# A change to a kernel

A Trainium2 kernel in raw Bass. Each change is traced through the code before it is run; then its result is given, and at the end why.

## The inputs

From the reference program:

~~~python
D_MODEL = 1024
BATCH = 1
SEQ = 512
DEPTH = 1
GDN_HEADS = 8
GDN_DK = 128
GDN_DV = 128
GDN_CONV = 4
CHUNK = 64
SC_WIDTH = D_MODEL
SC_CONV = 3
D_FF_RAW = (8 * D_MODEL + 2) // 3
D_FF = (D_FF_RAW + 255) // 256 * 256
EPS = 1e-6
N_MOD = 6
QK_W = GDN_HEADS * GDN_DK
V_W = GDN_HEADS * GDN_DV
QKV_W = 2 * QK_W + V_W
Q_OFF = 0
K_OFF = Q_OFF + QK_W
V_OFF = K_OFF + QK_W
Z_OFF = V_OFF + V_W
A_OFF = Z_OFF + V_W
BETA_OFF = A_OFF + GDN_HEADS
SCB_OFF = BETA_OFF + GDN_HEADS
SCC_OFF = SCB_OFF + SC_WIDTH
SCX_OFF = SCC_OFF + SC_WIDTH
GA_OFF = SCX_OFF + SC_WIDTH
GB_OFF = GA_OFF + D_MODEL
IN_COLS = GB_OFF + D_MODEL
DEPTH_2 = 2
N_MIXERS = 4
NORM_EPS = 1e-6
ROPE_THETA = 10000.0
HEAD_DIM = 64
NEG_INF = -1e30
POOL_WINDOWS = (2, 4, 8, 16)
POOL_GROUP = D_MODEL // len(POOL_WINDOWS)
DIFF_HEADS = D_MODEL // (2 * HEAD_DIM)
DIFF_SUBLN_EPS = 1e-5
Q_BLOCK = 128
LRU_WIDTH = D_MODEL
LRU_BLOCKS = D_MODEL // HEAD_DIM
LRU_BLOCK_DIM = LRU_WIDTH // LRU_BLOCKS
LRU_CONV = 4
def setup_inputs(seed=0):
    out = dict(first_inputs(seed))
    for name, value in second_inputs(seed + 1).items():
        if name != "x":
            out[name + "_2"] = value
    return out
def setup_inputs(seed=0):
    import zlib
    import numpy as np
    out = dict(_drawn_inputs(seed))
    spreads = {}
    factors = {'norm1_w': 6.455,
     'gdn_norm_w': 64.0,
     'norm2_w': 64.0,
     'diff_lam_q1_2': 4.619,
     'diff_lam_k1_2': 3.298,
     'diff_lam_k2_2': 2.911,
     'ffn_conv_b_2': 4.737,
     'gdn_a_log': 3.138}
    for name, (base, spread) in spreads.items():
        noise = np.random.default_rng([zlib.crc32(name.encode()), seed]).standard_normal(out[name].shape)
        drawn = base * np.exp(spread * noise) if base else spread * noise
        out[name] = jnp.asarray(drawn.astype(out[name].dtype))
    for name, factor in factors.items():
        out[name] = (out[name] * factor).astype(out[name].dtype)
    return out
~~~

## The kernel

This version passes the check below. Parts that the changes do not touch are left out, as marked.

~~~python
from contextlib import ExitStack
import numpy as np
import concourse.bass as bass
from concourse import mybir
F32, F32R, I32 = mybir.dt.float32, mybir.dt.float32r, mybir.dt.int32
ALU = mybir.AluOpType
ACT = mybir.ActivationFunctionType
AX_X = mybir.AxisListType.X
MULT, ADD, SUB = ALU.mult, ALU.add, ALU.subtract
P = 128
T = 512
D = 1024
KD = D // P
NC = T // P
H = 8
FF = 2816
KF = FF // P
UPS = KF // 2
RING = 4
WINDOWS = (2, 4, 8, 16)
# ... lines 21 to 31 left out
V_BADA, V_BADAF, V_N1, V_N2, V_NF, V_C, V_MIX, V_PSC, V_FIN = 0, 48, 64, 72, 80, 88, 96, 112, 120
V_CONV, V_SCONV, V_GNW, V_SUB = 128, 224, 248, 249
V_FCW = (256, 384)
V_FCB, V_FFN = 322, 366
PACK_ROWS = (128, 122, 126, 66)
C_ID, C_ONE, C_LOW, C_L1, C_UP, C_COL = 0, P, 2 * P, 3 * P, 4 * P, 5 * P
C_FREQ, C_SIGN, C_MEAN, C_INVD, C_ZERO = C_COL, C_COL + 1, C_COL + 2, C_COL + 3, C_COL + 4
# ... lines 39 to 43 left out
S_MS, S_RSTD, S_KSQ, S_KSS, S_KN = 8, 12, 16, 20, 24
# ... lines 45 to 47 left out
S_MAX, S_NEG, S_SUM, S_REC, S_L = 16, 20, 24, 28, 32
# ... lines 49 to 77 left out
    half = WINDOWS[g] // 2
# ... lines 79 to 83 left out
        self.before = n0 + step * i
        self.loads = n0 // 2 + (step // 2) * i
    def ahead(self):
        return Tile(self.n0 + RING, self.step, self.i)
# ... lines 88 to 90 left out
    def tile(self, t, i):
        return Tile(self.tile0 + t, self.tiles, i) if self.times > 1 else Tile(self.tile0 + t)
    def out(self, j, i):
        b = self.banks[j]
        loop = self.banks.count(b) * i if self.times > 1 else 0
        return b, self.base[b] + self.banks[:j].count(b) + loop
# ... lines 97 to 101 left out
        self.tiles, self.outs = 0, [0] * 8
    def stage(self, tiles, banks, times=1):
        s = Stage(self.tiles, tiles, tuple(self.outs), tuple(banks), times)
        self.tiles += tiles * times
        for b in range(8):
            self.outs[b] += s.banks.count(b) * times
        return s
# ... lines 109 to 126 left out
HEAD_FILL.update(kb_rows=2, x_pairs=3, o_sums=2, o_norm_rows=2)
LAST_FILL = {name: 1 for name in ["kv_tokens", "g_rows", "kk_qk", "kb_rows"] + [f"y{_n}" for _n in range(LEVELS)]}
LAST_FILL.update(x_pairs=2, o_sums=2, o_norm_rows=2)
# ... lines 130 to 142 left out
def block_kernel(nc, a, out):
    stream = Stream()
# ... lines 145 to 147 left out
    LAST = stream.stage(4, [0, 1] * 2)
    GATE_B = stream.stage(4, [0, 1] * 2, 2)
    GATE = stream.stage(8, [0, 1] * 4, 2)
# ... lines 151 to 160 stand in the diff
    ATT_WO = stream.stage(1, [0, 1] * 4)
    UP.append(stream.stage(4, [0, 1, 5, 6], UPS))
    DOWN.append(stream.stage(12, [0, 1] * 2, 2))
    N_TILES = stream.tiles
    N_MIX, N_FFN, N_OUT1, N_FFN0, N_ATT, N_FFN1, N_OUT2 = range(7)
# ... lines 166 to 172 stand in the diff
        return KD * SCALED_NORMS.index(r)
    AB_LINKS = 26
    Z_BANK = {(0, 0): 4, (1, 0): 7, (2, 0): 5, (3, 0): 6, (0, 1): 0, (1, 1): 1, (2, 1): 4, (3, 1): 7}
    ctx = ExitStack()
    with ctx:
        place = [(nc.sbuf_base + 63) // 64 * 64]
        def sb(name, shape, dt=F32, at=None):
            size = int(np.prod(shape[1:])) * 4
            off = place[0] if at is None else at
            if at is None:
                place[0] += size
            assert off + size <= nc.sbuf_usable_end, (name, off + size, nc.sbuf_usable_end)
            return nc.alloc_sbuf_tensor_at(name, list(shape), dt, offset=off)
        raw = sb("raw", [P, 2, KD, P])
# ... lines 187 to 192 stand in the diff
        masks = sb("masks", [P, LEVELS, P])
        vec = sb("vec", [P, 4 * P])
# ... lines 195 to 198 left out
        small = sb("small", [P, 80])
        alog = sb("alog", [P, H])
        state = sb("state", [P, P])
# ... lines 202 to 208 stand in the diff
        wide = place[0]
        end = nc.sbuf_usable_end // 64 * 64
        ident, ones = cst[:, C_ID:C_ID + P], cst[:, C_ONE:C_ONE + P]
        one_col = cst[:, C_ONE:C_ONE + 1]
        inv_d_col = cst[:, C_INVD:C_INVD + 1]
# ... lines 214 to 235 left out
        act_hi = sb("act_hi", [P, KF, T], F32R, at=wide)
        act_lo = sb("act_lo", [P, KF, T], F32R, at=wide + 2048 * KF)
# ... lines 238 to 242 left out
        at = {n: sb("at_" + n, [P, T], at=wide + 2048 * j) for j, n in enumerate(names)}
# ... lines 244 to 249 left out
        a_sb = sb("a_sb", [P, 2, T], at=wide + 2048 * 23)
        at_hi = sb("a_t_hi", [P, NC, T], F32R, at=wide + 2048 * 25)
# ... lines 252 to 258 stand in the diff
        def part_z(v, p):
            return v[:, T * p:T * p + T]
        def chunks(v):
            return v.rearrange("p (n c) -> p n c", n=NC)
        def part(v, n):
            return v[:, P * n:P * n + P]
# ... lines 265 to 274 left out
        def col(buf, c):
            return buf[:, c:c + 1] if isinstance(c, int) else buf[:, bass.ds(c, 1)]
# ... lines 277 to 280 left out
        def sem(name):
            return ctx.enter_context(nc.semaphore(name))
        w_landed = [sem("w_landed0"), sem("w_landed1")]
        hi_ready, lo_ready = sem("hi_ready"), sem("lo_ready")
        tile_done = sem("tile_done")
        out_used = {b: sem(f"out_used{b}") for b in (0, 1, 5, 6)}
        cst_in, pack_in, x_in, ab_in = sem("cst_in"), sem("pack_in"), sem("x_in"), sem("ab_in")
        ada_in = [sem(f"ada_in{n}") for n in range(4)]
        bands_in, pos_in, lam_in_s, out_done = sem("bands_in"), sem("pos_in"), sem("lam_in_s"), sem("out_done")
# ... lines 290 to 294 left out
        fsq_act, fsq_add = sem("fsq_act"), sem("fsq_add")
        n_pe, n_dve, n_pool, sq_last = sem("n_pe"), sem("n_dve"), sem("n_pool"), sem("sq_last")
        n_t, n_ht, n_hi, h_ready = sem("n_t"), sem("n_ht"), sem("n_hi"), sem("h_ready")
        g_pe, g_dve, g_act, g_pool = sem("g_pe"), sem("g_dve"), sem("g_act"), sem("g_pool")
        cv_act, cv_dve, sc_dve = sem("cv_act"), sem("cv_dve"), sem("sc_dve")
        ada_land = [sem("ada_land0"), sem("ada_land1")]
        ada_own = sem("ada_own")
        sc_split, mixed, mix_hi, mix_lo = sem("sc_split"), sem("mixed"), sem("mix_hi"), sem("mix_lo")
        f_act, f_dve, f_hi, f_lo = sem("f_act"), sem("f_dve"), sem("f_hi"), sem("f_lo")
        pl_hi, pl_lo, pl_sq, pl_own = sem("pl_hi"), sem("pl_lo"), sem("pl_sq"), sem("pl_own")
        pl_cross, pl_scaled, pl_sums, pl_mean = sem("pl_cross"), sem("pl_scaled"), sem("pl_sums"), sem("pl_mean")
        pl_rstd, pl_shift, shift_out, pl_z = sem("pl_rstd"), sem("pl_shift"), sem("shift_out"), sem("pl_z")
# ... lines 307 to 313 stand in the diff
        w_in, w_ada, w_ada_f = rows(a["w_in"][0]), rows(a["w_ada"][0]), rows(a["w_ada_f"])
        w_gdn, w_sc, w_o = rows(a["w_gdn_proj"][0]), rows(a["w_sc_out"][0]), rows(a["w_o"][0])
# ... lines 316 to 319 left out
        out_t = out[0].rearrange("(n p) d -> p n d", p=P)
# ... lines 321 to 325 left out
        def _(sp):
# ... lines 327 to 372 left out
            sp.wait_ge(tile_done, DOWN[0].tile(9, 1).before + 1)
# ... lines 374 to 387 left out
            with sp.Fori(0, H - 2) as i:
                wo_rows(ATT_H, i, i)
                for t, which in enumerate((1, 0, 2)):
                    load(ATT_H.tile(1 + t, i), cols(w_qkv, i * P + (which * D + 2 * P)))
# ... lines 392 to 400 stand in the diff
            minus_half = small[:, S_HALF:S_HALF + 1].to_broadcast([P, NC])
            done = {"own": 0, "sum": 0}
            def add_square(m):
                if m == 0:
                    nc.gpsimd.tensor_tensor(sq_sum[:], x[:, m], x[:, m], MULT).then_inc(sq_done, 1)
                else:
                    pool.wait_ge(sq_done, done["sum"])
                    nc.gpsimd.tensor_tensor(sq_tmp[:], x[:, m], x[:, m], MULT).then_inc(sq_own, 1)
                    done["own"] += 1
                    pool.wait_ge(sq_own, done["own"])
                    nc.gpsimd.tensor_tensor(sq_sum[:], sq_sum[:], sq_tmp[:], ADD).then_inc(sq_done, 1)
                done["sum"] += 1
# ... lines 413 to 506 left out
        def _(act):
            def split(tile):
                if isinstance(tile.before, int) and tile.before >= N_TILES:
                    return
                act.wait_ge(w_landed[tile.raw], 16 * tile.loads + 16)
                if tile.n0 >= RING:
                    act.wait_ge(tile_done, tile.before - 3)
                nc.scalar.activation(w_hi[:, tile.slot], raw[:, tile.raw], ACT.Copy).then_inc(hi_ready, 1)
            def next_tile(stage, t, i):
                tile = stage.tile(t, i)
                split(tile.ahead())
                act.wait_ge(tile_done, tile.before + 1)
                return stage.out(t, i)
            def weighted(m):
                b, before = DOWN[0].out(m % 4, m // 4)
                act.wait_ge(out_used[b], before + 1)
                nc.scalar.activation(h_hi[:, m], x[:, m], ACT.Copy, scale=col(wsc[:, W_GAIN], m)).then_inc(pl_hi, 1)
                if m >= 3:
                    act.wait_ge(pl_scaled, m - 2)
                nc.scalar.activation(tmp[:, 2 + m % 2] if m else scaled_sq, x[:, m], ACT.Square,
                                     scale=col(wsc[:, 2], m)).then_inc(pl_sq, 1)
            def shifted(m):
                act.wait_ge(n_t, m + 1)
                nc.scalar.activation(x[:, m], tmp[:, 2 + m % 2], ACT.Identity, bias=col(mod, SHF + m)).then_inc(n_ht, 1)
            def shifted_hi(r, shift):
# ... lines 532 to 552 stand in the diff
                return v.rearrange("(r p) -> r p", p=P)
# ... lines 554 to 614 left out
                def ahead(t):
                    split(stage.tile(t, i).ahead())
# ... lines 617 to 702 left out
            def rope_tables():
                act.wait_ge(rp_dve, 8)
                nc.scalar.activation(at["sin"][:], tmp[:, 0], ACT.Sin).then_inc(rp_act, 1)
                nc.scalar.activation(tmp[:, 1], tmp[:, 0], ACT.Abs).then_inc(rp_act, 1)
                act.wait_ge(rp_act, 2)
                nc.scalar.activation(at["cos"][:], tmp[:, 1], ACT.Sin, bias=small[:, S_PI2:S_PI2 + 1], scale=-1.0)\
# ... lines 709 to 737 stand in the diff
            for p in range(2):
                act.wait_ge(pl_shift, p + 1)
                nc.scalar.activation(part_z(shift_z, p), bank(p), ACT.Copy).then_inc(shift_out, 1)
# ... lines 741 to 749 left out
            split(POOLW.tile(0, 0).ahead())
# ... lines 751 to 763 stand in the diff
                act.wait_ge(tile_done, tile.before + 1)
                b, before = stage.out(j, i)
                act.wait_ge(rp_dve, roped(n))
                for q in range(4):
                    swapped = nc.scalar.activation(at["swap"][32 * q:32 * q + 32], ps[32 * (q ^ 1):32 * (q ^ 1) + 32, b, :],
                                                   ACT.Copy)
                swapped.then_inc(rp_act, 1)
# ... lines 771 to 781 stand in the diff
                if m < KD - 1:
                    act.wait_ge(wo_out, (KD - 1) * h + m + 1)
                else:
                    split(tile.ahead())
                    act.wait_ge(tile_done, tile.before + 1)
                act.wait_ge(wo_add, KD * h + m + 1)
                nc.scalar.activation(wo_s[:, m % 4], bank(b), ACT.Copy).then_inc(out_used[b], 1)
            def att_head(stage, i, h, wo, nxt):
                t0, j0 = (1, KD) if wo else (0, 0)
                for q in range(NC):
# ... lines 792 to 796 left out
                    for c in range(2):
                        s = 2 * (q % 2) + c
                        e = nc.scalar.activation(prob[:, q % 2, c], bank(2 + s), ACT.Exp, bias=small[:, S_NEG + s:S_NEG + s + 1],
                                                 scale=0.125, accum_out=small[:, S_SUM + s:S_SUM + s + 1])
# ... lines 801 to 827 left out
            att_head(ATT_7, 0, H - 1, True, False)
# ... lines 829 to 840 stand in the diff
                if isinstance(tile.before, int) and tile.before >= N_TILES:
                    return
                dve.wait_ge(hi_ready, tile.before + 1)
                nc.vector.tensor_tensor(w_lo[:, tile.slot], raw[:, tile.raw], w_hi[:, tile.slot].bitcast(F32), SUB)\
                  .then_inc(lo_ready, 1)
            def next_tile(stage, t, i):
                tile = stage.tile(t, i)
                split(tile.ahead())
                dve.wait_ge(tile_done, tile.before + 1)
                return stage.out(t, i)
            def add_square(r, m):
                base = (KD - 2) * DVE_SUMS.index(r)
# ... lines 853 to 859 stand in the diff
            def token_factor(r, late=None):
                if r != N_MIX:
                    mean_squares(r)
                if late is not None:
                    split(late)
                dve.wait_ge(n_pe, 2 * r + 2)
            def normed_shift(r, scale, shift, late=None):
                token_factor(r, late)
                def lo(m):
                    dve.wait_ge(n_hi, split_base(r) + m + 1)
                    nc.vector.scalar_tensor_tensor(h_lo[:, m], tmp[:, 2 + m % 4], shift(m), h_hi[:, m].bitcast(F32), ADD, SUB)\
                      .then_inc(h_ready, 1)
                for m in range(KD):
                    if m >= 4:
                        dve.wait_ge(h_ready, split_base(r) + m - 3)
                    nc.vector.scalar_tensor_tensor(tmp[:, 2 + m % 4], x[:, m], scale(m), bank(3), MULT, MULT).then_inc(n_ht, 1)
# ... lines 876 to 898 stand in the diff
                dve.wait_ge(pro_pe, m + 1)
# ... lines 900 to 1004 left out
                def ahead(t):
                    split(stage.tile(t, i).ahead())
# ... lines 1007 to 1198 left out
            def rope_tables():
# ... lines 1200 to 1210 left out
                nc.vector.tensor_scalar(ang, ang, 3.1415925, -3.1415925, ALU.min, ALU.max).then_inc(rp_dve, 1)
                dve.wait_ge(rp_act, 1)
# ... lines 1213 to 1219 stand in the diff
                        b, before = next_tile(UP[f], 2 * j, i)
                        if f == 0:
# ... lines 1222 to 1241 stand in the diff
                def down():
                    for n in range(KD):
                        m, i = n % 4, n // 4
                        for c in range(2):
                            split(DOWN[f].tile(3 * m + c, i).ahead())
                        last = DOWN[f].tile(3 * m + 2, i)
                        dve.wait_ge(tile_done, last.before + 1)
                        b, before = DOWN[f].out(m, i)
                        if f == 0:
                            nc.vector.scalar_tensor_tensor(x[:, n], bank(b), col(mod, G2 + n), x[:, n], MULT, ADD)\
                              .then_inc(out_used[b], 1)
# ... lines 1253 to 1258 stand in the diff
                    dve.wait_ge(out_used[b], before + 1)
                    if m:
                        dve.wait_ge(pl_cross, m)
                        nc.vector.scalar_tensor_tensor(cross, x[:, m], col(wsc[:, W_CROSS], m), cross, MULT, ADD).then_inc(pl_cross, 1)
                    else:
                        nc.vector.tensor_scalar(cross, x[:, m], col(wsc[:, W_CROSS], m), None, MULT).then_inc(pl_cross, 1)
                    if m == KD - 1:
                        mean_squares(N_OUT1)
                    weighted_lo(m)
# ... lines 1268 to 1323 left out
            z_out(3, 0)
            for m in range(4, KD):
# ... lines 1326 to 1343 stand in the diff
            nc.vector.tensor_reduce(small[0:1, S_MAX:S_MAX + 2], lam_in[:, :, 0], AX_X, ADD).then_inc(rp_dve, 1)
# ... lines 1345 to 1350 stand in the diff
                dve.wait_ge(rp_act, 2 * n + 5)
                nc.vector.tensor_tensor(at["rot"][:], bank(b), at["cos"][:], MULT).then_inc(out_used[b], 1)
                nc.vector.tensor_tensor(at["swap"][:], at["swap"][:], at["sin"][:], MULT).then_inc(rp_dve, 1)
# ... lines 1354 to 1356 left out
                dve.wait_ge(rp_act, 2 * n + 6)
                nc.vector.tensor_tensor(at[name + "_lo"][:], at["rot"][:], at[name + "_hi"][:].bitcast(F32), SUB)\
# ... lines 1359 to 1365 stand in the diff
                t0, j0 = (1, KD) if wo else (0, 0)
                def own(name):
# ... lines 1368 to 1408 left out
                dve.wait_ge(t_pe, step(ATT_PE, "sums", h))
                nc.vector.tensor_scalar(col4(S_OMS), bank(7)[:, 0:NC], SUBLN_EPS, None, ADD).then_inc(t_dve, 1)
                dve.wait_ge(t_pe, step(ATT_PE, "rows", h))
                nc.vector.tensor_tensor(at["o_n"][:], at["o_s"][:], bank(6), MULT).then_inc(t_dve, 1)
                if nxt:
                    rope_tile(stage, t0 + 1, j0 + 1, i, 2 * h + 3, "q")
# ... lines 1415 to 1439 stand in the diff
                b, before = out
                if not (isinstance(before, int) and before == 0):
                    pe.wait_ge(out_used[b], before)
                return b
            def term(dst, tile, k, hi, lo, first, last):
                nc.tensor.matmul(dst, w_hi[:, tile.slot, k], hi, start=first, stop=False)
                nc.tensor.matmul(dst, w_hi[:, tile.slot, k], lo, start=False, stop=False)
                return nc.tensor.matmul(dst, w_lo[:, tile.slot, k], hi, start=False, stop=last)
            def quarter(stage, t, j, i, q):
# ... lines 1449 to 1452 left out
                for k in (2 * q, 2 * q + 1):
                    last = term(bank(stage.banks[j]), tile, k, h_hi[:, k], h_lo[:, k], k == 0, k == KD - 1)
                if q == 3:
                    last.then_inc(tile_done, 1)
            def product(stage, t, i, hi, lo):
                tile = stage.tile(t, i)
                pe.wait_ge(lo_ready, tile.before + 1)
                b = open_out(stage.out(t, i))
                for k in range(KD):
                    last = term(bank(b), tile, k, hi[:, k], lo[:, k], k == 0, k == KD - 1)
# ... lines 1463 to 1469 stand in the diff
                    pe.wait_ge(lo_ready, tile.before + 1)
                    pairs.append((tile, open_out(stage.out(t, 0))))
                for k in range(together):
                    pe.wait_ge(ready[0], ready[1] + k + 1)
                    for tile, b in pairs:
                        last = term(bank(b), tile, k, hi[:, k], lo[:, k], k == 0, k == KD - 1)
# ... lines 1476 to 1481 stand in the diff
                        last = term(bank(b), tile, k, hi[:, k], lo[:, k], False, k == KD - 1)
                    if together < KD:
                        last.then_inc(tile_done, 1)
# ... lines 1485 to 1488 left out
            def sums(r, between=None):
# ... lines 1490 to 1493 left out
                last = r == N_MIX
# ... lines 1495 to 1498 left out
                if not last:
                    if r in POOL_SUMS:
# ... lines 1501 to 1514 stand in the diff
                for n in range(NC):
                    t = turn(part(bank(m), n), x_tok[:, n, P * m:P * m + P])
# ... lines 1517 to 1645 left out
            product_group([(WO, t) for t in range(3)], h_hi, h_lo, (mix_lo, 0), 5)
# ... lines 1647 to 1669 stand in the diff
                tile = POOLW.tile(p, 0)
                pe.wait_ge(lo_ready, tile.before + 1)
# ... lines 1672 to 1677 left out
                for g in (0, 1):
                    for k in (0, 1):
# ... lines 1680 to 1682 left out
                        last = z_term(dst, tile, g, k, rows_hi, rows_lo)
# ... lines 1684 to 1721 left out
            pe.wait_ge(bands_ready, NC)
            for m in range(KD):
                g = m // 2
                b = open_out(POOLW.out(m, 0))
                pe.wait_ge(z_ready, NC * (m // 4 + 1))
                for n in range(NC):
                    lo, hi = band_span(n, g)
                    last = nc.tensor.matmul(bank(b)[:, lo:hi], part(z_tok[:, n], m), bands[:, n, g, 0:hi - lo],
                                            start=n == 0, stop=n == NC - 1, skip_group_check=True)
# ... lines 1731 to 1740 stand in the diff
            pe.sem_inc(t_pe, 1)
            def projection(stage, i, h, ms):
                tile = stage.tile(0, i)
                if ms[0] == 0:
                    pe.wait_ge(lo_ready, tile.before + 1)
                    pe.wait_ge(t_dve, step(ATT_DVE, "lo", h))
                for m in ms:
                    b = open_out(stage.out(m, i))
                    last = term(bank(b), tile, m, at["ao_hi"][:], at["ao_lo"][:], True, True)
# ... lines 1750 to 1755 left out
            def att_head(stage, i, h, wo, nxt):
                t0, j0 = (1, KD) if wo else (0, 0)
# ... lines 1758 to 1761 left out
                for q in range(NC):
# ... lines 1763 to 1767 left out
                    if wo:
# ... lines 1769 to 1774 stand in the diff
                for q in range(NC):
# ... lines 1776 to 1800 left out
            with pe.Fori(0, H - 2) as i:
                att_head(ATT_H, i, i + 1, True, True)
# ... lines 1803 to 1818 stand in the diff
    from concourse import mybir as _mybir
# ... lines 1820 to 1823 left out
    arrays.update(const_tile=tile, const_masks=masks, const_bands=bands)
# ... lines 1825 to 1830 left out
~~~

## The check

Each version is built for the chip and then run in the instruction-level simulator with its race detector on. The run must end, and the outputs must be finite and agree with the reference within bounds. A version can fail by a data race, a semaphore race, a deadlock, NaN or inf, wrong values, a read of memory that it has not written, or a refusal by the build. The simulator fills memory that was never written with NaN and refuses most reads of bytes that still belong to an earlier tile.

## Change 1, to the kernel above

~~~diff
--- before.py
+++ after.py
@@ -151,10 +151,10 @@
     WO = stream.stage(4, [0, 1, 5, 6], 2)
     UP = [stream.stage(4, [0, 1, 5, 6], UPS)]
     DOWN = [stream.stage(12, [0, 1] * 2, 2)]
-    POOLW = stream.stage(2, [5, 6] * 4)
+    POOLW = stream.stage(2, [5, 6, 0, 1] * 2)
     UP.append(stream.stage(4, [0, 1, 5, 6], UPS))
     DOWN.append(stream.stage(12, [0, 1] * 2, 2))
-    ATT_Q = stream.stage(3, [0, 1, 0])
+    ATT_Q = stream.stage(3, [0, 1, 5])
     ATT_0 = stream.stage(3, [0, 1, 0])
     ATT_H = stream.stage(4, [0, 1] * 4 + [0, 1, 0], H - 2)
     ATT_7 = stream.stage(1, [0, 1] * 4)
@@ -166,7 +166,8 @@
     SPLIT_NORMS = (N_MIX, N_FFN, N_FFN0, N_ATT, N_FFN1)
     POOL_SUMS = (N_MIX, N_FFN, N_OUT1, N_ATT, N_OUT2)
     DVE_SUMS = (N_FFN0, N_FFN1)
-    SCALED_NORMS = (N_MIX, N_FFN, N_OUT1, N_FFN0, N_ATT, N_FFN1, N_OUT2)
+    SCALED_NORMS = (N_MIX, N_FFN, N_OUT1)
+    LATE_NORMS = (N_FFN0, N_ATT, N_FFN1)
     def split_base(r):
         return KD * SPLIT_NORMS.index(r)
     def scaled_base(r):
@@ -187,6 +188,7 @@
         w_hi = sb("w_hi", [P, RING, KD, P], F32R)
         w_lo = sb("w_lo", [P, RING, KD, P], F32R)
         x = sb("x", [P, KD, T])
+        h_hi_at = place[0]
         h_hi = sb("h_hi", [P, KD, T], F32R)
         h_lo = sb("h_lo", [P, KD, T], F32R)
         cst = sb("cst", [P, C_COL + 8])
@@ -202,7 +204,7 @@
         g_tok = sb("g_tok", [P, NC, 16])
         b_tok = sb("b_tok", [P, NC, 16])
         bh_tok = sb("bh_tok", [P, NC, 16])
-        work = place[0]
+        work = place[0] = (place[0] + 63) // 64 * 64
         sq_sum = sb("sq_sum", [P, T])
         sq_tmp = sb("sq_tmp", [P, T])
         tmp = sb("tmp", [P, 6, T])
@@ -252,7 +254,7 @@
         at_lo = sb("a_t_lo", [P, NC, T], F32R, at=wide + 2048 * 29)
         wo_s = sb("wo_s", [P, 4, T], at=wide + 2048 * 33)
         lam_in = masks[0:1, 0:2].rearrange("o c (e d) -> o c e d", e=2)
-        o_tok = sb("o_tok", [P, NC, D], at=wide)
+        o_tok = sb("o_tok", [P, NC, D], at=h_hi_at)
         ps = ctx.enter_context(nc.psum_tensor("ps", [P, 8, T], F32))
         def bank(b):
             return ps[:, b, :]
@@ -307,7 +309,9 @@
         z_ready, bands_ready = sem("z_ready"), sem("bands_ready")
         t_pe, t_dve, t_act, t_pool = sem("t_pe"), sem("t_dve"), sem("t_act"), sem("t_pool")
         rp_pe, rp_act, rp_dve, wo_add = sem("rp_pe"), sem("rp_act"), sem("rp_dve"), sem("wo_add")
-        fin_pe, fin_act = sem("fin_pe"), sem("fin_act")
+        fin_pe, fin_act, fin_x = sem("fin_pe"), sem("fin_act"), sem("fin_x")
+        fin_half, fin_dve, rows_out, rope_rows = sem("fin_half"), sem("fin_dve"), sem("rows_out"), sem("rope_rows")
+        f_gu = sem("f_gu")
         wo_out, pl_out = sem("wo_out"), sem("pl_out")
         def rows(w):
             return w.rearrange("(k p) c -> p k c", p=P)
@@ -392,9 +396,11 @@
             wo_rows(ATT_7, 0, H - 2)
             wo_rows(ATT_WO, 0, H - 1)
             feed_forward(2)
-            for m in range(KD):
-                sp.wait_ge(fin_act, m + 1)
-                sp.dma_start(out_t[:, :, m * P:m * P + P], o_tok[:, :, m * P:m * P + P]).then_inc(out_done, 16)
+            for n in range(NC):
+                for half, ready in enumerate((fin_dve, fin_act)):
+                    cs = slice(T * half, T * half + T)
+                    sp.wait_ge(ready, n + 1)
+                    sp.dma_start(out_t[:, n, cs], o_tok[:, n, cs]).then_inc(out_done, 16)
             sp.wait_ge(out_done, 16 * KD)
         @block.gpsimd
         def _(pool):
@@ -532,21 +538,35 @@
                 for m in range(KD):
                     act.wait_ge(n_ht, scaled_base(r) + m + 1)
                     nc.scalar.activation(h_hi[:, m], tmp[:, 2 + m % 4], ACT.Identity, bias=shift(m)).then_inc(n_hi, 1)
-            def normed_hi(r):
-                for m in range(KD):
-                    act.wait_ge(n_ht, scaled_base(r) + m + 1)
-                    nc.scalar.activation(h_hi[:, m], tmp[:, 2 + m % 4], ACT.Copy).then_inc(n_hi, 1)
+            def unnormed_hi(r, gain, m):
+                nc.scalar.activation(h_hi[:, m], x[:, m], ACT.Copy, scale=col(vec, gain + m)).then_inc(n_hi, 1)
+            def keep_rows(r):
+                act.wait_ge(n_pe, 2 * r + 2)
+                nc.scalar.activation(sq_tmp[:], bank(3), ACT.Copy).then_inc(rows_out, 1)
             def square(r, m):
-                if m >= 4:
-                    act.wait_ge(fsq_add, (KD - 2) * DVE_SUMS.index(r) + max(1, m - 4))
-                nc.scalar.activation(tmp[:, 2 + m % 4], x[:, m], ACT.Square).then_inc(fsq_act, 1)
+                if m >= 6:
+                    act.wait_ge(fsq_add, (KD - 2) * DVE_SUMS.index(r) + 1)
+                nc.scalar.activation(tmp[:, m % 6], x[:, m], ACT.Square).then_inc(fsq_act, 1)
             def square_last(stage):
                 b, before = stage.out(3, 1)
                 act.wait_ge(out_used[b], before + 1)
                 nc.scalar.activation(tmp[:, 5], x[:, KD - 1], ACT.Square).then_inc(sq_last, 1)
-            def output(m):
-                act.wait_ge(fin_pe, m + 1)
-                nc.scalar.activation(o_tok[:, :, P * m:P * m + P], chunks(bank(4 + m % 2)), ACT.Copy).then_inc(fin_act, 1)
+            def final_weighted(m):
+                if m >= 4:
+                    act.wait_ge(fin_pe, m - 3)
+                b, before = DOWN[2].out(m % 4, m // 4)
+                act.wait_ge(out_used[b], before + 1)
+                nc.scalar.activation(tmp[:, m % 4], x[:, m], ACT.Copy, scale=col(vec, V_FIN + m)).then_inc(fin_x, 1)
+            def first_half():
+                act.wait_ge(fin_pe, 4)
+                for n in range(NC):
+                    nc.scalar.activation(o_tok[:, n, 0:T], bank(3 + n), ACT.Copy).then_inc(fin_half, 1)
+            def second_half():
+                act.wait_ge(fin_pe, KD)
+                act.wait_ge(n_pool, N_OUT2 + 1)
+                for n in range(NC):
+                    nc.scalar.activation(o_tok[:, n, T:2 * T], bank(3 + n), ACT.Copy, scale=small[:, S_RSTD + n:S_RSTD + n + 1])\
+                      .then_inc(fin_act, 1)
             act.dma_start(cst[:], a["const_tile"]).then_inc(cst_in, 16)
             act.dma_start(masks[:], a["const_masks"]).then_inc(cst_in, 16)
             def by_tile(v):
@@ -709,29 +729,47 @@
                   .then_inc(rp_act, 1)
             def feed_forward(f):
                 base = 0 if f == 0 else 2 * UPS + 4 * UPS * (f - 1)
+                own = 4 * UPS * (f - 1)
                 with act.Fori(0, UPS) as i:
                     for j in range(2):
-                        b, before = next_tile(UP[f], 2 * j, i)
                         if f == 0:
+                            b, before = next_tile(UP[f], 2 * j, i)
                             nc.scalar.activation(tmp[:, j], bank(b), ACT.Tanh, scale=0.5).then_inc(f_act, 1)
                         else:
-                            nc.scalar.activation(tmp[:, 2 + j], bank(b), ACT.Identity,
+                            split(UP[f].tile(2 * j, i).ahead())
+                            b, before = UP[f].out(2 * j, i)
+                            act.wait_ge(out_used[b], before + 1)
+                            nc.scalar.activation(tmp[:, 2 + j], tmp[:, j], ACT.Identity,
                                                  bias=col(vec, 2 * i + (V_FCB + KF * (f - 1) + j)),
                                                  scale=col(vec, 2 * i + (V_FCW[f - 1] + KF + j))).then_inc(f_act, 1)
-                            act.wait_ge(out_used[b], before + 1)
+                            act.wait_ge(f_dve, 4 * i + (own + 2 * j + 2))
                             nc.scalar.activation(tmp[:, j], tmp[:, 2 + j], ACT.Gelu).then_inc(f_act, 1)
                         split(UP[f].tile(2 * j + 1, i).ahead())
                         b, before = UP[f].out(2 * j + 1, i)
-                        act.wait_ge(out_used[b], before + 1)
+                        if f == 0:
+                            act.wait_ge(out_used[b], before + 1)
+                        else:
+                            act.wait_ge(f_gu, 2 * i + (2 * UPS * (f - 1) + j + 1))
                         nc.scalar.activation(dyn(act_hi, 2 * i + j), tmp[:, 4 + j], ACT.Copy).then_inc(f_hi, 1)
                 if f == 1:
                     rope_tables()
                 for n in range(24):
+                    m = n // 3
                     if n == 23:
                         square_last(DOWN[f])
+                        if f == 1:
+                            unnormed_hi(N_ATT, V_MIX + KD, m)
                     split(DOWN[f].tile(n % 12, n // 12).ahead())
                     if f == 0 and n % 3 == 2:
-                        weighted(n // 3)
+                        weighted(m)
+                    if f == 1 and n % 3 == 2 and m < KD - 1:
+                        b, before = DOWN[f].out(m % 4, m // 4)
+                        act.wait_ge(out_used[b], before + 1)
+                        unnormed_hi(N_ATT, V_MIX + KD, m)
+                    if f == 2 and n % 3 == 2:
+                        final_weighted(m)
+                        if m == 5:
+                            first_half()
             act.wait_ge(mod_ready, 5)
             shifted_hi(N_FFN, lambda m: col(mod, SH2 + m))
             feed_forward(0)
@@ -751,13 +789,14 @@
             for m in range(KD):
                 b, before = POOLW.out(m, 0)
                 act.wait_ge(out_used[b], before + 1)
+                unnormed_hi(N_FFN0, V_FFN, m)
                 square(N_FFN0, m)
             split(POOLW.tile(1, 0).ahead())
-            normed_hi(N_FFN0)
+            keep_rows(N_FFN0)
             feed_forward(1)
-            normed_hi(N_ATT)
             act.wait_ge(rp_dve, 11)
             nc.scalar.activation(small[0:1, S_NEG:S_NEG + 2], small[0:1, S_MAX:S_MAX + 2], ACT.Exp).then_inc(rp_act, 1)
+            keep_rows(N_ATT)
             def rope_tile(stage, t, j, i, n, name):
                 tile = stage.tile(t, i)
                 split(tile.ahead())
@@ -771,11 +810,7 @@
                 act.wait_ge(rp_dve, roped(n) + 2)
                 nc.scalar.activation(at[name][:], at["rot"][:], ACT.Copy).then_inc(rp_act, 1)
             def v_tile(stage, t, j, i):
-                tile = stage.tile(t, i)
-                split(tile.ahead())
-                act.wait_ge(tile_done, tile.before + 1)
-                b, before = stage.out(j, i)
-                nc.scalar.activation(at["v_f"][:], bank(b), ACT.Copy).then_inc(out_used[b], 1)
+                split(stage.tile(t, i).ahead())
             def projection(stage, i, h, m):
                 b, before = stage.out(m, i)
                 tile = stage.tile(0, i)
@@ -829,12 +864,12 @@
             for m in range(KD):
                 b, before = ATT_WO.out(m, 0)
                 act.wait_ge(out_used[b], before + 1)
+                unnormed_hi(N_FFN1, V_FFN + KD, m)
                 square(N_FFN1, m)
             split(ATT_WO.tile(0, 0).ahead())
-            normed_hi(N_FFN1)
+            keep_rows(N_FFN1)
             feed_forward(2)
-            for m in range(KD):
-                output(m)
+            second_half()
         @block.vector
         def _(dve):
             def split(tile):
@@ -853,7 +888,27 @@
                 dve.wait_ge(fsq_act, KD * DVE_SUMS.index(r) + m + 1)
                 if m > 1:
                     dve.wait_ge(fsq_add, base + m - 1)
-                nc.vector.tensor_tensor(sq_sum[:], tmp[:, 2] if m == 1 else sq_sum[:], tmp[:, 2 + m % 4], ADD).then_inc(fsq_add, 1)
+                nc.vector.tensor_tensor(sq_sum[:], tmp[:, 0] if m == 1 else sq_sum[:], tmp[:, m % 6], ADD).then_inc(fsq_add, 1)
+            def unnormed_lo(r, gain, m):
+                dve.wait_ge(n_hi, split_base(r) + m + 1)
+                nc.vector.scalar_tensor_tensor(h_lo[:, m], x[:, m], col(vec, gain + m), h_hi[:, m].bitcast(F32), MULT, SUB)\
+                  .then_inc(h_ready, 1)
+            def unnormed(r, gain, new_x, late):
+                los = 0
+                for m in range(KD):
+                    new_x(m)
+                    if m >= 3 and los < 3:
+                        unnormed_lo(r, gain, los)
+                        los += 1
+                for m in range(los, KD):
+                    unnormed_lo(r, gain, m)
+                    if m == los:
+                        add_square(r, 1)
+                for m in range(2, KD - 1):
+                    add_square(r, m)
+                for tile in late:
+                    split(tile)
+                mean_squares(r)
             def mean_squares(r):
                 dve.wait_ge(n_pe, 2 * r + 1)
                 nc.vector.tensor_scalar(col4(S_MS), bank(2)[:, 0:NC], EPS, None, ADD).then_inc(n_dve, 1)
@@ -876,23 +931,6 @@
                     if m:
                         lo(m - 1)
                 lo(KD - 1)
-            def normed_gain(r, gain, late=None):
-                token_factor(r, late)
-                def lo(m):
-                    dve.wait_ge(n_hi, split_base(r) + m + 1)
-                    nc.vector.tensor_tensor(h_lo[:, m], tmp[:, 2 + m % 4], h_hi[:, m].bitcast(F32), SUB).then_inc(h_ready, 1)
-                for m in range(KD):
-                    if m >= 4:
-                        if r == N_OUT2:
-                            dve.wait_ge(fin_pe, m - 3)
-                        else:
-                            dve.wait_ge(h_ready, split_base(r) + m - 3)
-                    nc.vector.scalar_tensor_tensor(tmp[:, 2 + m % 4], x[:, m], vec[:, gain + m:gain + m + 1], bank(3), MULT, MULT)\
-                      .then_inc(n_ht, 1)
-                    if r in SPLIT_NORMS and m:
-                        lo(m - 1)
-                if r in SPLIT_NORMS:
-                    lo(KD - 1)
             nc.vector.memset(raw[:], 0.0).then_inc(pro_dve, 1)
             nc.vector.memset(small[:], 0.0).then_inc(pro_dve, 1)
             for m in range(0, KD, 2):
@@ -1213,7 +1251,7 @@
                 nc.vector.tensor_scalar(at["sin"][:], at["sin"][:], cst[:, C_SIGN:C_SIGN + 1], None, MULT).then_inc(rp_dve, 1)
             def feed_forward(f):
                 base = 0 if f == 0 else 2 * UPS + 4 * UPS * (f - 1)
-                own = 2 * UPS * (f - 1)
+                own = 4 * UPS * (f - 1)
                 with dve.Fori(0, UPS) as i:
                     for j in range(2):
                         g, u, gu = tmp[:, 2 + j], 2 * j + 1, tmp[:, 4 + j]
@@ -1222,20 +1260,25 @@
                             dve.wait_ge(f_act, 2 * i + j + 1)
                             nc.vector.scalar_tensor_tensor(g, tmp[:, j], 1.0, bank(b), ADD, MULT).then_inc(out_used[b], 1)
                         else:
+                            gs = tmp[:, j]
+                            nc.vector.tensor_tensor(gs, bank(b), sq_tmp[:], MULT).then_inc(out_used[b], 1)
+                            dve.wait_ge(out_used[b], before + 1)
                             dve.wait_ge(f_act, 4 * i + (base + 2 * j + 1))
-                            nc.vector.scalar_tensor_tensor(g[:, 1:T], bank(b)[:, 0:T - 1], col(vec, 2 * i + (V_FCW[f - 1] + j)),
+                            nc.vector.scalar_tensor_tensor(g[:, 1:T], gs[:, 0:T - 1], col(vec, 2 * i + (V_FCW[f - 1] + j)),
                                                            g[:, 1:T], MULT, ADD).then_inc(f_dve, 1)
-                            dve.wait_ge(f_dve, 2 * i + (own + j + 1))
-                            nc.vector.scalar_tensor_tensor(g[:, 0:T - 1], bank(b)[:, 1:T],
+                            dve.wait_ge(f_dve, 4 * i + (own + 2 * j + 1))
+                            nc.vector.scalar_tensor_tensor(g[:, 0:T - 1], gs[:, 1:T],
                                                            col(vec, 2 * i + (V_FCW[f - 1] + 2 * KF + j)),
-                                                           g[:, 0:T - 1], MULT, ADD).then_inc(out_used[b], 1)
+                                                           g[:, 0:T - 1], MULT, ADD).then_inc(f_dve, 1)
                         bu, before_u = next_tile(UP[f], u, i)
                         if f == 0:
                             dve.wait_ge(out_used[b], before + 1)
                             nc.vector.scalar_tensor_tensor(gu, g, 0.5, bank(bu), MULT, MULT).then_inc(out_used[bu], 1)
                         else:
+                            nc.vector.tensor_tensor(gu, bank(bu), sq_tmp[:], MULT).then_inc(out_used[bu], 1)
+                            dve.wait_ge(out_used[bu], before_u + 1)
                             dve.wait_ge(f_act, 4 * i + (base + 2 * j + 2))
-                            nc.vector.tensor_tensor(gu, tmp[:, j], bank(bu), MULT).then_inc(out_used[bu], 1)
+                            nc.vector.tensor_tensor(gu, tmp[:, j], gu, MULT).then_inc(f_gu, 1)
                         dve.wait_ge(f_hi, 2 * i + (KF * f + j + 1))
                         nc.vector.tensor_tensor(dyn(act_lo, 2 * i + j), gu, dyn(act_hi, 2 * i + j).bitcast(F32), SUB)\
                           .then_inc(f_lo, 1)
@@ -1253,6 +1296,9 @@
                             weighted(n, b, before)
                         else:
                             nc.vector.tensor_tensor(x[:, n], x[:, n], bank(b), ADD).then_inc(out_used[b], 1)
+                        if f == 1:
+                            dve.wait_ge(out_used[b], before + 1)
+                            unnormed_lo(N_ATT, V_MIX + KD, n)
                         if n < KD - 1:
                             split(last.ahead())
                 def weighted(m, b, before):
@@ -1326,18 +1372,17 @@
                 outer(m)
                 z_out(m - 4, 1)
             split(POOLW.tile(0, 0).ahead())
-            for m in range(KD):
+            def pooled_in(m):
                 b, before = POOLW.out(m, 0)
                 dve.wait_ge(pl_out, m + 1)
                 dve.wait_ge(n_ht, scaled_base(N_OUT1) + m + 1)
                 nc.vector.scalar_tensor_tensor(x[:, m], bank(b), vec[:, V_PSC + m:V_PSC + m + 1], x[:, m], MULT, ADD)\
                   .then_inc(out_used[b], 1)
-                if m >= 3:
-                    add_square(N_FFN0, m - 2)
-            add_square(N_FFN0, KD - 2)
-            normed_gain(N_FFN0, V_FFN, POOLW.tile(1, 0).ahead())
+            unnormed(N_FFN0, V_FFN, pooled_in, (POOLW.tile(1, 0).ahead(),))
+            dve.wait_ge(rows_out, 1)
             feed_forward(1)
-            normed_gain(N_ATT, V_MIX + KD, DOWN[1].tile(11, 1).ahead())
+            split(DOWN[1].tile(11, 1).ahead())
+            mean_squares(N_ATT)
             dve.wait_ge(lam_in_s, 64)
             nc.vector.tensor_tensor(lam_in[:, :, 0], lam_in[:, :, 0], lam_in[:, :, 1], MULT).then_inc(rp_dve, 1)
             dve.wait_ge(rp_dve, 10)
@@ -1345,6 +1390,15 @@
             dve.wait_ge(rp_act, 4)
             nc.vector.scalar_tensor_tensor(small[0:1, S_SUM:S_SUM + 1], small[0:1, S_NEG:S_NEG + 1], LAM_INIT,
                                            small[0:1, S_NEG + 1:S_NEG + 2], ADD, SUB).then_inc(rp_dve, 1)
+            dve.wait_ge(n_pe, 2 * N_ATT + 2)
+            for name in ("cos", "sin"):
+                nc.vector.tensor_tensor(at[name][:], at[name][:], bank(3), MULT).then_inc(rope_rows, 1)
+            dve.wait_ge(rope_rows, 2)
+            def v_tile(stage, t, j, i):
+                split(stage.tile(t, i).ahead())
+                b, before = stage.out(j, i)
+                dve.wait_ge(tile_done, stage.tile(t, i).before + 1)
+                nc.vector.tensor_tensor(at["v_f"][:], bank(b), sq_tmp[:], MULT).then_inc(out_used[b], 1)
             def rope_tile(stage, t, j, i, n, name):
                 split(stage.tile(t, i).ahead())
                 b, before = stage.out(j, i)
@@ -1359,7 +1413,8 @@
                   .then_inc(rp_dve, 1)
             rope_tile(ATT_Q, 0, 0, 0, 0, "k")
             rope_tile(ATT_Q, 1, 1, 0, 1, "q")
-            split(ATT_Q.tile(2, 0).ahead())
+            dve.wait_ge(rows_out, 2)
+            v_tile(ATT_Q, 2, 2, 0)
             dve.wait_ge(rp_pe, 2)
             nc.vector.tensor_copy(small[:, S_LAM:S_LAM + 1], bank(7)[:, 0:1]).then_inc(t_dve, 1)
             def att_head(stage, i, h, wo, nxt):
@@ -1415,25 +1470,28 @@
                 dve.wait_ge(t_act, step(ATT_ACT, "hi", h))
                 nc.vector.tensor_tensor(at["ao_lo"][:], at["o_n"][:], at["ao_hi"][:].bitcast(F32), SUB).then_inc(t_dve, 1)
                 if nxt:
-                    split(stage.tile(t0 + 2, i).ahead())
+                    v_tile(stage, t0 + 2, j0 + 2, i)
             att_head(ATT_0, 0, 0, False, True)
             with dve.Fori(0, H - 2) as i:
                 att_head(ATT_H, i, i + 1, True, True)
             att_head(ATT_7, 0, H - 1, True, False)
             dve.wait_ge(wo_add, KD * (H - 1) + 4)
-            for m in range(KD):
+            def attended_in(m):
                 b, before = ATT_WO.out(m, 0)
                 if m < KD - 1:
                     dve.wait_ge(wo_out, (KD - 1) * (H - 1) + m + 1)
                 else:
                     dve.wait_ge(tile_done, ATT_WO.tile(0, 0).before + 1)
                 nc.vector.tensor_tensor(x[:, m], x[:, m], bank(b), ADD).then_inc(out_used[b], 1)
-                if m >= 3:
-                    add_square(N_FFN1, m - 2)
-            add_square(N_FFN1, KD - 2)
-            normed_gain(N_FFN1, V_FFN + KD, ATT_WO.tile(0, 0).ahead())
+            unnormed(N_FFN1, V_FFN + KD, attended_in, (ATT_WO.tile(0, 0).ahead(),))
+            dve.wait_ge(rows_out, 3)
             feed_forward(2)
-            normed_gain(N_OUT2, V_FIN)
+            mean_squares(N_OUT2)
+            dve.wait_ge(n_pool, N_OUT2 + 1)
+            dve.wait_ge(fin_half, NC)
+            for n in range(NC):
+                nc.vector.tensor_scalar(o_tok[:, n, 0:T], o_tok[:, n, 0:T], small[:, S_RSTD + n:S_RSTD + n + 1], None, MULT)\
+                  .then_inc(fin_dve, 1)
         @block.tensor
         def _(pe):
             def open_out(out):
@@ -1463,7 +1521,7 @@
                 last.then_inc(tile_done, 1)
             def turn(dst, src, n_rows=P):
                 return nc.tensor.transpose(dst, src, ident[0:n_rows, 0:n_rows])
-            def product_group(outs, hi, lo, ready, together=KD):
+            def product_group(outs, hi, lo, ready, together=KD, between=None):
                 pairs = []
                 for stage, t in outs:
                     tile = stage.tile(t, 0)
@@ -1476,6 +1534,8 @@
                         if k == KD - 1:
                             last.then_inc(tile_done, 1)
                 for n, (tile, b) in enumerate(pairs):
+                    if between is not None and n < 2:
+                        between(n)
                     for k in range(together, KD):
                         if n == 0:
                             pe.wait_ge(ready[0], ready[1] + k + 1)
@@ -1501,14 +1561,19 @@
                         pe.wait_ge(sq_last, POOL_SUMS.index(r))
                     else:
                         pe.wait_ge(fsq_act, KD * (DVE_SUMS.index(r) + 1))
+                    last_sq = tmp[:, 5 if r in POOL_SUMS else (KD - 1) % 6]
                     for n in range(NC):
-                        s = nc.tensor.matmul(bank(2)[:, n:n + 1], part(tmp[:, 5], n), inv_d_col, start=False, stop=True, skip_group_check=True)
+                        s = nc.tensor.matmul(bank(2)[:, n:n + 1], part(last_sq, n), inv_d_col, start=False, stop=True, skip_group_check=True)
                 s.then_inc(n_pe, 1)
             def norm(r):
                 if r != N_MIX:
                     sums(r)
+                rows(r)
+            def rows(r):
                 pe.wait_ge(n_pool, r + 1)
                 rows_of(3, S_RSTD).then_inc(n_pe, 1)
+            def late_norm(r):
+                return lambda n: rows(r) if n else sums(r)
             pe.wait_ge(x_in, 16)
             pe.wait_ge(cst_in, 32)
             for m in range(KD):
@@ -1647,23 +1712,39 @@
             for n in range(3, KD):
                 product(WO, n % 4, n // 4, h_hi, h_lo)
             def feed_forward(f, r):
-                product_group([(UP[f], t) for t in range(3)], h_hi, h_lo, (h_ready, split_base(r)), 5)
+                product_group([(UP[f], t) for t in range(3)], h_hi, h_lo, (h_ready, split_base(r)), 5,
+                              late_norm(r) if r in LATE_NORMS else None)
                 product(UP[f], 3, 0, h_hi, h_lo)
                 rest = UP[f].after_first()
                 with pe.Fori(0, UPS - 1) as i:
                     for t in range(4):
                         product(rest, t, i, h_hi, h_lo)
-                with pe.Fori(0, 2) as i:
-                    for m in range(4):
-                        b = open_out(DOWN[f].out(m, i))
-                        for c in range(3):
-                            tile = DOWN[f].tile(3 * m + c, i)
-                            pe.wait_ge(lo_ready, tile.before + 1)
-                            pe.wait_ge(f_lo, KF * f + min(KD * (c + 1), KF))
-                            for k in range(min(KD, KF - KD * c)):
-                                n = KD * c + k
-                                last = term(bank(b), tile, k, act_hi[:, n], act_lo[:, n], n == 0, n == KF - 1)
-                            last.then_inc(tile_done, 1)
+                def down(m, i):
+                    b = open_out(DOWN[f].out(m, i))
+                    for c in range(3):
+                        tile = DOWN[f].tile(3 * m + c, i)
+                        pe.wait_ge(lo_ready, tile.before + 1)
+                        pe.wait_ge(f_lo, KF * f + min(KD * (c + 1), KF))
+                        for k in range(min(KD, KF - KD * c)):
+                            n = KD * c + k
+                            last = term(bank(b), tile, k, act_hi[:, n], act_lo[:, n], n == 0, n == KF - 1)
+                        last.then_inc(tile_done, 1)
+                if f < 2:
+                    with pe.Fori(0, 2) as i:
+                        for m in range(4):
+                            down(m, i)
+                else:
+                    for n in range(KD):
+                        down(n % 4, n // 4)
+                        if n:
+                            final_turn(n - 1)
+            def final_turn(m):
+                pe.wait_ge(fin_x, m + 1)
+                if m == 4:
+                    pe.wait_ge(fin_half, NC)
+                for n in range(NC):
+                    t = turn(part(bank(3 + n), m % 4), part(tmp[:, m % 4], n))
+                t.then_inc(fin_pe, 1)
             norm(N_FFN)
             feed_forward(0, N_FFN)
             def shift_products(p):
@@ -1731,10 +1812,8 @@
                 last.then_inc(pl_out, 1)
             pe.wait_ge(rp_dve, 1)
             nc.tensor.matmul(bank(4), ones[32:33, :], pos_f[32:33, :], start=True, stop=True).then_inc(rp_pe, 1)
-            norm(N_FFN0)
             feed_forward(1, N_FFN0)
-            norm(N_ATT)
-            product_group(((ATT_Q, 0), (ATT_Q, 1)), h_hi, h_lo, (h_ready, split_base(N_ATT)))
+            product_group(((ATT_Q, 0), (ATT_Q, 1)), h_hi, h_lo, (h_ready, split_base(N_ATT)), 5, late_norm(N_ATT))
             product(ATT_Q, 2, 0, h_hi, h_lo)
             pe.wait_ge(rp_dve, ROPE_SETUP)
             nc.tensor.matmul(bank(7)[:, 0:1], ones[0:1, :], small[0:1, S_SUM:S_SUM + 1], start=True, stop=True).then_inc(rp_pe, 1)
@@ -1769,6 +1848,9 @@
                         projection(stage, i, h - 1, (2 * q, 2 * q + 1))
                     if q == 0:
                         open_out(stage.out(0, i))
+                        if stage is ATT_0:
+                            b, before = ATT_Q.out(2, 0)
+                            pe.wait_ge(out_used[b], before + 1)
                         for n in range(NC):
                             t = turn(part(bank(6), n), part(at["v_f"], n))
                         t.then_inc(t_pe, 1)
@@ -1803,16 +1885,9 @@
             att_head(ATT_7, 0, H - 1, True, False)
             for q in range(4):
                 projection(ATT_WO, 0, H - 1, (2 * q, 2 * q + 1))
-            norm(N_FFN1)
             feed_forward(2, N_FFN1)
-            norm(N_OUT2)
-            for m in range(KD):
-                pe.wait_ge(n_ht, scaled_base(N_OUT2) + m + 1)
-                if m >= 2:
-                    pe.wait_ge(fin_act, m - 1)
-                for n in range(NC):
-                    t = turn(part(bank(4 + m % 2), n), part(tmp[:, 2 + m % 4], n))
-                t.then_inc(fin_pe, 1)
+            sums(N_OUT2)
+            final_turn(KD - 1)
 def kernel(**inputs):
     import numpy as _np
     import concourse.bacc as _bacc
~~~

### Trace

1. Hunks in order.
- POOLW banks `[5, 6] * 4` become `[5, 6, 0, 1] * 2`; ATT_Q's third output moves from bank 0 to bank 5.
- SCALED_NORMS shrinks and LATE_NORMS is new.
- `work` is aligned, and `o_tok` moves from `wide` onto `h_hi`.
- New semaphores: fin_x, fin_half, fin_dve, rows_out, rope_rows, f_gu.
- SP stores 4 x 2 half rows, gated by fin_dve and fin_act.
- ACT: unnormed_hi, keep_rows (bank 3 into sq_tmp), six-slot squares, final_weighted, first_half, second_half, and a new feed_forward order.
- DVE: unnormed, gate and up multiplied by sq_tmp, f_dve doubled, f_gu, v_tile, cos/sin scaled by bank 3, final scaling of o_tok.
- PE: `between` in product_group, `last_sq`, `final_turn` inside DOWN[2], and a v wait for ATT_0.

2. POOLW outputs. With `[5, 6, 0, 1] * 2`, m = 0..7 go to banks 5, 6, 0, 1, 5, 6, 0, 1. `out` adds earlier uses to `base[b]`, so m = 2 has `before` = base[0] and m = 6 has base[0] + 1. The reader `pooled_in` takes the bank through POOLW.out, as does ACT's out_used wait ahead of `unnormed_hi` and `square`, and both agree with this.

3. Does anything outside the stream counts own banks 0 and 1 here? `Z_BANK` has `(0, 1): 0` and `(1, 1): 1`, besides `(2, 0): 5` and `(3, 0): 6`. Its entries put token chunk n, half p in a PSUM bank. POOLW is a stage of 2 tiles whose outputs are the 8 pooled results, so the eight z outputs are not in `outs`, and base[0] cannot include them. The shift products also pass through bank(0) and bank(1) (`bank(p)` into shift_z, then shift_out).

4. Who guards the z banks against the pooled products? The PE line is `pe.wait_ge(z_ready, NC * (m // 4 + 1))`: m = 0..3 wait for 4, m = 4..7 for 8. The operand `part(z_tok[:, n], m)` spans columns 128m, so half p = m // 4, and z_ready = 4 means that the four half-0 z outputs are done.
DVE order is `z_out(3, 0)`, then for m = 4..7 `outer(m)` and `z_out(m - 4, 1)`. So z_ready reaches 4 after z_out(3, 0); z_out(0, 1), the reader of bank 0, comes after outer(4).

5. The old banks: m = 0..3 used only 5 and 6, owned by z (2, 0) and (3, 0). Both are read once z_ready is 4, so that wait freed the very banks that m = 0 and m = 1 write. m = 2 and 3 reused them under out_used.

6. The new banks, by hand.
- m = 0: bank 5, z_ready >= 4, safe.
- m = 1: bank 6, z_ready >= 4, safe.
- m = 2: bank 0, out_used[0] >= base[0] already true, z_ready >= 4 already true. PE issues a `start=True` matmul on bank 0, all 128 partitions. DVE may still have outer(4) and z_out(0, 1) to do.
- m = 3: bank 1, the same against z_out(1, 1).
- m = 4: z_ready >= 8, too late for m = 2 and 3.

So PE overwrites bank 0 while z_out(0, 1) has yet to read it or is reading it. The Trainium skill (the PSUM page) says that TensorE writing and VectorE reading one bank and quadrant at once is a collision, which the hardware does not arbitrate.

7. Can another wait close this? The half-1 z matmuls and z_out's body are left out. `bands_ready >= NC` stands before the m loop and concerns the bands. A wait on the reuse of bank 4 by (2, 1) or bank 7 by (3, 1) needs z (0, 0) and (1, 0) read, both in half 0. `pl_out` goes from PE to DVE, the wrong way. No printed wait makes PE see z_out(0, 1) before m = 2; the suspicion stands.

8. Late norm order, a deadlock? For N_FFN0, PE does k = 0..4 on three tiles, then `sums`, k = 5..7 of tile 0, `rows`, and the rest. DVE runs lo 0..2 between new_x, then lo 3, add_square 1, lo 4..7, add_squares 2..6, the late split and `mean_squares`, which waits n_pe 2r + 1 from `sums`. The early h_ready counts need nothing from PE's sums. UP tile 2 is split by `POOLW.tile(0, 0).ahead()` beforehand. No cycle.
For N_ATT there are two pairs, so both `between` calls run. ATT_Q tiles 0 and 1 are split ahead of DOWN tiles 8 and 9, before the deferred tile 11. No cycle.

9. Squares: m = 6 and 7 go to tmp[0] and tmp[1]; ACT waits fsq_add base + 1, which is add_square(1), the reader of both. PE reads `(KD - 1) % 6` = 1 as the last square. DVE's next write of tmp[1] follows rows_out, whose ACT copy waits for `n_pe` 2r + 2, after the sums. Closed.

10. Feed-forward counts. Per trip f_dve rises by 4 (two per j) and `own` is 4 * UPS * (f - 1). At i = 0, j = 0 ACT waits 2, at j = 1 it waits 4; at i = 10, j = 1, f = 1 it waits 44 = 4 * 11. f_gu rises by 2 a trip and ACT waits 2i + j + 1. Gelu overwrites tmp[j] only after both DVE tap reads. DVE overwrites tmp[j] in the next trip after its own product with Gelu's result, and that product is covered by f_hi through f_gu. Closed.

11. ATT_Q and v: v uses bank 5. DVE multiplies it by sq_tmp after rows_out >= 2, and ATT_0's PE waits for that bank's out_used before turning v_f. For ATT_H, v of the previous head is in bank 0, which out(0, i) counts. One PSUM input per instruction, legal for VectorE. The printed orders close this.

12. Final path: o_tok is 4 * 1024 * 4 = 16 KiB, as is h_hi. PE's last h_hi read is in UP[2], and first_half writes after fin_pe 4, behind DOWN products on PE. Banks 3..6 take columns of m = 0..3; m = 4 waits fin_half 4 before reuse. final_weighted(4) waits fin_pe 1 before reusing tmp[0]. SP's eight stores give 128 = 16 * KD. Closed.

13. Ranking: the one fault that stays open is bank 0 (and bank 1) at POOLW m = 2 and 3, where z_ready = 4 does not cover z (0, 1) and (1, 1). It is a missing order, which the race detector should meet as a PE write against a DVE read in PSUM, before any comparison of values. A left-out wait for half 1 before the loop could rescue it. The forecast is a data race.

Verdict before the run: it fails with a data race (chance of passing: 25 in 100).

### Result

The version failed with a data race.

~~~text
PsumBankConflict: PSUM bank conflict (core 0): PE WRITE(ps) and the earlier DVE READ(ps) both use PSUM bank 0, partitions 0-31, and nothing orders them: the earlier instruction is DVE instruction #982 and engine PE is only synchronized with DVE instructions through #980.
Prior Instruction I-4516 : DVE TensorScalarPtr wait:S[shift_out]>=2 out=[dt.float32@z_tok_115_set+512:[[4096, 128], [1, 512]]] in=[dt.float32@ps_set:[[4096, 128], [1, 512]], dt.float32@small_62_set+12:[[80, 128], [1, 1]], dt.float32@shift_z_116_set+512:[[1024, 128], [1, 512]]] op0=AluOpType.mult reverse0=False op1=AluOpType.add reverse1=False apply_transpose=False is_tensor_scalar_addr=False is_scalar_tensor_tensor=True is_tensor_tensor_scan=False negate_second_output=False  update:S[z_ready]++1
Current Instruction I-7866 :  PE Matmult wait:S[z_ready]>=4 out=[dt.float32@ps_set:[[4096, 128], [1, 130]]] in=[dt.float32@bands_114_set+144:[[2304, 128], [1, 130]], dt.float32@z_tok_115_set+256:[[4096, 128], [1, 128]]] start_tensor_calc=True stop_tensor_calc=False tile_size=(128, 128) tile_position=(0, 0) 
~~~

## Trying a fix

Step 6 found this. PE I-7866 writes bank 0 at `z_ready` >= 4; DVE I-4516, reading the same bank for half 1 of chunk 0, makes the fifth increment. So m = 2 must await 5 and, by the same slip in bank 1, m = 3 must await 6.

~~~diff
--- before.py
+++ after.py
@@ -1805,5 +1805,5 @@
                 g = m // 2
                 b = open_out(POOLW.out(m, 0))
-                pe.wait_ge(z_ready, NC * (m // 4 + 1))
+                pe.wait_ge(z_ready, NC + max(0, m - 1) if m < 4 else 2 * NC)
                 for n in range(NC):
                     lo, hi = band_span(n, g)
~~~

The waits become 4, 4, 5, 6, 8, 8, 8, 8, so the reads of z (0, 1) and (1, 1) precede the writes to banks 0 and 1. DVE finishes its z outputs before it takes any pooled result, so a deadlock is unlikely. The first race may have hidden another fault: bank 5 now holds v of ATT_Q, and attention scores also use bank 5, with their issue order partly left out. Chance of passing: 70 in 100.

The patched version failed with a data race.

~~~text
PsumBankConflict: PSUM bank conflict (core 0): Activation READ(ps) and the earlier DVE READ(ps) both use PSUM bank 3, partitions 0-31, and nothing orders them: the earlier instruction is DVE instruction #1243 and engine Activation is only synchronized with DVE instructions through #1240. Two engines may not access one 2048-byte PSUM bank within the same 32-partition quadrant at the same time, reads included and whether or not their bytes overlap (here partitions 0-127 on DVE and 0-127 on Activation): the bank is one single-ported RAM per partition and the hardware does not arbitrate. On trn2 the NEFF runs to completion and NRT reports TRAINIUM_NC_ERROR_TYPE_PSUM_COLLISION (NRT_EXEC_COMPLETED_WITH_ERR, code 1004), a colliding read can return corrupted data and a colliding Activation or DVE write is mostly dropped; measured for every pairing of a PE write, an Activation read or write and a DVE read or write in one block, clean across quadrants and across banks. Order the two with a semaphore wait, or put them on different banks. (neuron-cc's scheduler fences such pairs, in a pass conco
~~~

### A second try, on top of the first

The bank 0 race is gone; another fault that it hid now shows, missed by the first try. The message, cut at its end, has Activation and DVE both reading bank 3: DVE instruction #1243 is unordered, Activation being synchronized only through #1240. In the code, `keep_rows(N_ATT)` copies `bank(3)` to `sq_tmp` after `n_pe` 2 * N_ATT + 2, and DVE multiplies `cos` and `sin` by `bank(3)` after the same count. PE's rows release both at once. Activation's earlier wait, `rp_dve` >= 11, covers only the lambda reduce, so #1243 is likely the `sin` product. The new `cos`/`sin` loop set it off. DVE must follow the copy: `rows_out` >= 2 gives that order and carries PE's write with it. The copies of N_FFN0 and N_FFN1 have no such second reader.

~~~diff
--- before.py
+++ after.py
@@ -1391,5 +1391,5 @@
             nc.vector.scalar_tensor_tensor(small[0:1, S_SUM:S_SUM + 1], small[0:1, S_NEG:S_NEG + 1], LAM_INIT,
                                            small[0:1, S_NEG + 1:S_NEG + 2], ADD, SUB).then_inc(rp_dve, 1)
-            dve.wait_ge(n_pe, 2 * N_ATT + 2)
+            dve.wait_ge(rows_out, 2)
             for name in ("cos", "sin"):
                 nc.vector.tensor_tensor(at[name][:], at[name][:], bank(3), MULT).then_inc(rope_rows, 1)
~~~

`rows_out` reaches 2 when Activation's second copy completes, after which DVE alone reads bank 3. Activation issues that copy before its rope tiles and needs only `rp_dve` 11 and PE's rows, both independent of the `cos`/`sin` products, so no cycle appears. The later wait for 2 is then already met. What remains is a third hidden fault, most likely around bank 5 in ATT_0 or the final turns, where some attention lines are left out. Chance of passing: 72 in 100.

The patched version passed the check.

With both waits in place the simulator reports neither conflict. The first wait was also run alone and left the conflict in bank 3; the second was not run without the first. No message reported bank 1, so the wait of m = 3 rests on `Z_BANK`. The message about bank 3 is cut before its instructions, so its two reads are named from the code. DVE did not have to be the one to follow: the rule asks for an order, and ACT's copy could instead have waited for the products. The later `rows_out` wait before `v_tile` is now redundant. "DVE alone reads bank 3" holds only until attention: `Exp` on ACT reads `bank(2 + s)`, bank 3 at s = 1.

## Why change 1 failed

The deciding rule, in the Trainium skill's PSUM page and the messages, is that two engines must be ordered on a bank and quadrant, reads against reads included. Before the change, count 4 covered the z reads of the only two banks that POOLW used, and at N_ATT DVE alone took the row factors from bank 3. On trn2 an overlap raises an error and can give wrong data; this was not run on a chip.

The trace in hindsight. The forecast was right. Step 6 decided it. Step 7 rested on left-out z bodies; the result settles its doubt about a hidden wait.

Step 13 is false: "the one fault that stays open". The second run reached another, the two unordered reads of bank 3 at N_ATT. Step 1 listed both readers, but step 11 tested only v.

To carry over. When outputs move to other PSUM banks, list every user of those banks outside the stage counter and recompute each hand-written wait against the last earlier use of the new bank by another engine; when a bank gains an access from a second engine, check that the two are ordered wherever they share a quadrant, two reads included.
